# A change to a kernel

A Trainium2 kernel in raw Bass. Each change is traced through the code before it is run; then its result is given, and at the end why.

## The inputs

From the reference program:

~~~python
D_MODEL = 1024
BATCH = 1
SEQ = 256
DEPTH = 2
DEC_BATCH = 1
DEC_SEQ = 64
PAST_LEN = 128
CHUNK = 64
WINDOW = 128
HEAD_DIM = 64
SWA_HEADS = 8
SWA_KV_HEADS = 2
FOX_HEADS = 8
D_FF = 2816
CONV_W = 3
ROPE_THETA = 10000.0
Q_BLOCK = 128
LN_EPS = 1e-5
NEG = -1e30
ALPHA = (2.0 * DEPTH) ** 0.25
BETA = (8.0 * DEPTH) ** -0.25
SWA_Q = SWA_HEADS * HEAD_DIM
SWA_KV = SWA_KV_HEADS * HEAD_DIM
FOX_W = FOX_HEADS * HEAD_DIM
SIZES = [SWA_Q, SWA_KV, SWA_KV, FOX_W, FOX_W, FOX_W, FOX_HEADS, D_MODEL, D_MODEL]
SPLIT_AT = [int(v) for v in np.cumsum(SIZES)[:-1]]
D_IN = int(sum(SIZES))
V_COLS = [(SWA_Q + SWA_KV, SWA_Q + 2 * SWA_KV), (SWA_Q + 2 * SWA_KV + 2 * FOX_W, SWA_Q + 2 * SWA_KV + 3 * FOX_W)]
SCALE = HEAD_DIM ** -0.5
kernel_name = 'hybrid_swa_sink_fox_convffn_stream_step'
_drawn_inputs = setup_inputs
def setup_inputs(seed: int = 0) -> dict:
    key = jax.random.key(seed)
    ks = jax.random.split(key, 32)
    f32 = jnp.float32
    nrm = lambda k, shape, s: jax.random.normal(k, shape, f32) * s
    swa_rows = min(WINDOW, PAST_LEN)
    col_scale = jnp.ones((D_IN,), f32)
    for lo, hi in V_COLS:
        col_scale = col_scale.at[lo:hi].set(BETA)
    return {
        'x_prompt': nrm(ks[0], (BATCH, SEQ, D_MODEL), 1.0),
        'x_sample': nrm(ks[1], (DEC_BATCH, DEC_SEQ, D_MODEL), 1.0),
        'cache_swa_k': nrm(ks[2], (DEPTH, DEC_BATCH, swa_rows, SWA_KV_HEADS, HEAD_DIM), 1.0),
        'cache_swa_v': nrm(ks[3], (DEPTH, DEC_BATCH, swa_rows, SWA_KV_HEADS, HEAD_DIM), 1.0),
        'cache_fox_k': nrm(ks[4], (DEPTH, DEC_BATCH, PAST_LEN, FOX_HEADS, HEAD_DIM), 1.0),
        'cache_fox_v': nrm(ks[5], (DEPTH, DEC_BATCH, PAST_LEN, FOX_HEADS, HEAD_DIM), 1.0),
        'cache_fox_logf': jax.nn.log_sigmoid(1.0 + nrm(ks[6], (DEPTH, DEC_BATCH, PAST_LEN, FOX_HEADS), 1.0)),
        'state_conv': nrm(ks[7], (DEPTH, DEC_BATCH, CONV_W - 1, D_FF), 1.0),
        'w_in': nrm(ks[8], (DEPTH, D_MODEL, D_IN), D_MODEL ** -0.5) * col_scale,
        'b_f': 1.0 + nrm(ks[9], (DEPTH, FOX_HEADS), 0.1),
        'attn_sink': nrm(ks[10], (DEPTH, SWA_HEADS), 0.1),
        'w_pa': nrm(ks[11], (DEPTH, SWA_Q, D_MODEL), SWA_Q ** -0.5),
        'w_pb': nrm(ks[12], (DEPTH, FOX_W, D_MODEL), FOX_W ** -0.5),
        'w_o': nrm(ks[13], (DEPTH, D_MODEL, D_MODEL), D_MODEL ** -0.5) * BETA,
        'ln1_g': 1.0 + nrm(ks[14], (DEPTH, D_MODEL), 0.02),
        'ln1_b': nrm(ks[15], (DEPTH, D_MODEL), 0.02),
        'w_gate': nrm(ks[16], (DEPTH, D_MODEL, D_FF), D_MODEL ** -0.5),
        'w_up': nrm(ks[17], (DEPTH, D_MODEL, D_FF), D_MODEL ** -0.5) * BETA,
        'conv_w': nrm(ks[18], (DEPTH, CONV_W, D_FF), CONV_W ** -0.5),
        'conv_b': nrm(ks[19], (DEPTH, D_FF), 0.01),
        'w_down': nrm(ks[20], (DEPTH, D_FF, D_MODEL), D_FF ** -0.5) * BETA,
        'ln2_g': 1.0 + nrm(ks[21], (DEPTH, D_MODEL), 0.02),
        'ln2_b': nrm(ks[22], (DEPTH, D_MODEL), 0.02),
    }
def setup_inputs(seed=0):
    import zlib
    import numpy as np
    out = dict(_drawn_inputs(seed))
    spreads = {}
    factors = {'cache_fox_k': 4.098,
     'cache_fox_v': 2.743,
     'cache_fox_logf': 8.0,
     'state_conv': 3.173,
     'attn_sink': 64.0,
     'conv_b': 35.562}
    for name, (base, spread) in spreads.items():
        noise = np.random.default_rng([zlib.crc32(name.encode()), seed]).standard_normal(out[name].shape)
        drawn = base * np.exp(spread * noise) if base else spread * noise
        out[name] = __import__('jax').numpy.asarray(drawn.astype(out[name].dtype))
    for name, factor in factors.items():
        out[name] = (out[name] * factor).astype(out[name].dtype)
    return out
~~~

## The kernel

This version passes the check below. Parts that the changes do not touch are left out, as marked.

~~~python
from contextlib import ExitStack
import numpy as np
import concourse.bass as bass
from concourse import mybir
P = 128
F32, F32R, BF16 = mybir.dt.float32, mybir.dt.float32r, mybir.dt.bfloat16
ALU = mybir.AluOpType
ACT = mybir.ActivationFunctionType
AX = mybir.AxisListType
DM, TP, TS, DEPTH, PAST = 1024, 256, 64, 2, 128
HD, DFF, CONV = 64, 2816, 3
CHUNK = 64
ALPHA = (2.0 * DEPTH) ** 0.25
SCALE = HD ** -0.5
# ... lines 15 to 17 left out
TOK = TP + TS
KC = DM // P
FT = DFF // P
KEYS = TOK + PAST
KV = 10
NH = 8
PAIRS = 8
C_QA, C_KA, C_VA, C_QB, C_KB, C_VB, C_F, C_GA, C_GB = 0, 512, 640, 768, 1280, 1792, 2304, 2312, 3336
P_STATE, P_CW, P_CB = 0, 2 * FT, 5 * FT
P_LN1G = 6 * FT
P_LN1B, P_LN2G, P_LN2B = P_LN1G + KC, P_LN1G + 2 * KC, P_LN1G + 3 * KC
P_ALL = P_LN1G + 4 * KC
ROWS_A = 5 * FT
ROWS_B = P_ALL - ROWS_A
CF_ID, CF_ROT, CF_MEAN, CF_COS, CF_SIN = 0, 128, 256, 384, 384 + TOK
CF_ALL = CF_SIN + TOK
CB_ID, CB_FOX, CB_SWA, CB_SMP, CB_SEL, CB_SELS = 0, 128, 512, 896, 1088, 1088 + NH * P
CB_ALL = CB_SELS + 4 * P
SLOTS = 4
# ... lines 37 to 59 stand in the diff
    n = 1
    while u + n < NU and UNITS[u + n] is None:
        n += 1
    return n
TILES = []
for _u in UNITS:
    if _u is None:
        continue
    if _u[0] == "pab":
# ... lines 69 to 72 left out
TILE = {t: n for n, t in enumerate(TILES)}
BY_SCALAR = ("forget", "ka", "va", "qa", "kb", "vb", "qb", "ga", "gb", "gate")
COPIED = {t: n + 1 for n, t in enumerate([t for t in TILES if t[0] in BY_SCALAR])}
N_COPIED = len(COPIED)
def last_unit(tile):
    kind, i = tile
    return AT[("pab", i)] if kind in ("pa", "pb") else AT[("down", i, 2)] if kind == "down" else AT[tile]
# ... lines 80 to 88 stand in the diff
at_unit(5, "rope", 2)
at_unit(5, "logft", 0)
at_unit(5, "kv", 0)
at_unit(5, "kv", 1)
# ... lines 93 to 114 stand in the diff
    USES.append(None)
USE = {u: n for n, u in enumerate(USES) if u}
KV_TILES = [("ka", 0), ("va", 0)] + [("kb", t) for t in range(4)] + [("vb", t) for t in range(4)]
LANDED_INPUTS = 14
# ... lines 119 to 150 left out
def build(nc, A, O):
    (y_prompt, y_sample, p_swa_k, p_swa_v, p_fox_k, p_fox_v, p_logf, p_conv,
     s_swa_k, s_swa_v, s_fox_k, s_fox_v, s_logf, s_conv) = O
    with ExitStack() as ctx:
        def sb(name, shape, dt=F32):
            return ctx.enter_context(nc.sbuf_tensor(name, shape, dt))
        def sem(name):
            return ctx.enter_context(nc.semaphore(name))
# ... lines 159 to 161 left out
        xT = sb("xT", [P, KC, TOK])
        act_hi = sb("act_hi", [P, KC, TOK], F32R)
        act_lo = sb("act_lo", [P, KC, TOK], F32R)
        arena0 = (nc.sbuf_base + 31) // 32 * 32
        sb("arena", [P, 2 * FT * TOK])
        def within(name, first, shape, dt=F32):
# ... lines 168 to 174 left out
        kv = within("kv", 3 * PAIRS * TOK + 5 * KEYS, [P, 3, KV * P])
        assert 3 * PAIRS * TOK + 5 * KEYS + 3 * KV * P <= 2 * FT * TOK
        gates = sb("gates", [P, 2 * KC, TOK])
        kcache = sb("kcache", [P, 5 * P])
# ... lines 179 to 183 left out
        par = sb("par", [P, P_ALL])
# ... lines 185 to 200 left out
        roped_a = sb("roped_a", [P, TOK])
        roped_b = sb("roped_b", [P, TOK])
        probs = sb("probs", [P, 2, 960])
        probs_t = sb("probs_t", [P, 3, 3 * P])
        nmax = sb("nmax", [P, PAIRS, 5])
        den = sb("den", [P, PAIRS, 5])
        sink_e = sb("sink_e", [P, 4, 5])
        rden = sb("rden", [P, PAIRS, 5])
        EXT = TOK + 4
        a_ext = sb("a_ext", [P, 2, EXT])
        conv = sb("conv", [P, 2, EXT - 2])
        hf = stage
# ... lines 213 to 220 stand in the diff
        mean_w = cf[:, CF_MEAN:CF_MEAN + P]
        cos, sin = cf[:, CF_COS:CF_COS + TOK], cf[:, CF_SIN:CF_SIN + TOK]
        id16 = cb[:, CB_ID:CB_ID + P]
        cb_wide = kv[:].rearrange("p a b -> p (a b)")[:, 0:CB_ALL]
        masks_in = sem("masks_in")
        constants_in = sem("constants_in")
        landed = [sem(f"landed{i}") for i in range(SLOTS)]
        inputs_in = sem("inputs_in")
        hi_made, lo_made = sem("hi_made"), sem("lo_made")
        unit_used = sem("unit_used")
        copied = sem("copied")
        a_gated, b_gated = sem("a_gated"), sem("b_gated")
        spare_done = sem("spare_done")
        cache_turned, logf_turned = sem("cache_turned"), sem("logf_turned")
        params_ready = sem("params_ready")
        x_copied = sem("x_copied")
        x_hi_made, x_split = sem("x_hi_made"), sem("x_split")
        z_ready, log_ready, logf_ready, f_ready = sem("z_ready"), sem("log_ready"), sem("logf_ready"), sem("f_ready")
        roped = sem("roped")
        kv_turned = sem("kv_turned")
        max_ready, exp_done, sink_done, probs_ready = (sem("max_ready"), sem("exp_done"), sem("sink_done"),
                                                       sem("probs_ready"))
# ... lines 243 to 249 stand in the diff
        gelu_done, h_ready, h_hi_made, h_split = sem("gelu_done"), sem("h_ready"), sem("h_hi_made"), sem("h_split")
        tail_copied, tails_turned = sem("tail_copied"), sem("tails_turned")
        y_copied = sem("y_copied")
        rows_free = sem("rows_free")
        kv_stored, logf_stored, conv_stored, stored = (sem("kv_stored"), sem("logf_stored"), sem("conv_stored"),
                                                       sem("stored"))
        set_once = sem("set_once")
        act_chain, dve_chain = sem("act_chain"), sem("dve_chain")
        gate_pass = sem("gate_pass")
        def n(l, k, per):
            return l * per + k
        def unit_n(l, u):
            return l * NU + u
        def released(l, key):
            kind, i = key
            return {"params": (params_ready, n(l, 1, 1)), "cache": (cache_turned, n(l, i + 1, 2)),
                    "rope": (roped, n(l, i + 1, 5)), "logft": (logf_turned, n(l, 1, 1)),
                    "kv": (kv_turned, n(l, i + 1, KV)), "tails": (tails_turned, n(l, 1, 1)),
# ... lines 268 to 275 stand in the diff
                return copied, n(l, COPIED[tile], N_COPIED)
            return {"pa": (a_gated, n(l, i + 1, KC)), "pb": (b_gated, n(l, i + 1, KC)),
                    "wo": (r_ready, n(l, i + 1, 2 * KC)), "down": (r_ready, n(l, KC + i + 1, 2 * KC)),
                    "up": (h_ready, n(l, i + 1, FT))}[kind]
        per_slot = [0] * SLOTS
        landed_at = []
        for u in range(NU):
            if UNITS[u]:
# ... lines 284 to 288 left out
        def spare(l, key):
            return bank[4 + USE[key] % 4], FIRST + n(l, USE[key] + 1, N_USES)
# ... lines 291 to 295 left out
        def _(sp):
# ... lines 297 to 302 left out
            with sp.Fori(0, DEPTH) as l:
                for u in range(NU):
# ... lines 305 to 326 left out
                    else:
                        w, c0 = {"ka": ("w_in", C_KA), "va": ("w_in", C_VA), "kb": ("w_in", C_KB),
# ... lines 329 to 333 left out
        def _(pool):
# ... lines 335 to 337 left out
            with pool.Fori(0, DEPTH) as l:
# ... lines 339 to 358 left out
                def store_kv(dst_p, dst_s, f0, nf, window_only):
# ... lines 360 to 364 left out
                    else:
                        pool.dma_start(dst_p[l, 0].rearrange("(t p) h d -> p t (h d)", p=P),
                                       kv[:, 0:2, cols]).then_inc(kv_stored, 16)
                        pool.dma_start(dst_s[l, 0].rearrange("t h d -> t (h d)"),
                                       kv[0:TS, 2, cols]).then_inc(kv_stored, 16)
# ... lines 370 to 380 left out
                pool.sem_inc(rows_free, 1)
# ... lines 382 to 384 left out
            pool.wait_ge(kv_stored, 16 * STORES_KV * DEPTH)
            pool.wait_ge(logf_stored, 32 * DEPTH)
            pool.wait_ge(conv_stored, 32 * DEPTH)
            pool.wait_ge(stored, 16 * (2 * DEPTH + 2))
        @block.tensor
        def _(pe):
            def claim(l, key):
                at = USE[key]
                if at >= 4:
                    pe.wait_ge(*released(l, USES[at - 4]))
                return bank[4 + at % 4]
            def claim_tile(l, tile):
                at = TILE[tile]
                if at >= 4:
                    pe.wait_ge(*tile_released(l, TILES[at - 4]))
                return bank[at % 4]
            def products(out, slot, n_chunks, hi, lo, k0, begin, end, ready=None, c0=0):
                for c in range(n_chunks):
                    if ready:
                        ready(k0 + c)
                    wh, wl = w_hi[:, slot, c0 + c, :], w_lo[:, slot, c0 + c, :]
                    pe.matmul(out, wh, hi[:, k0 + c, :], start=begin and c == 0, stop=False)
# ... lines 407 to 420 stand in the diff
                        pe.wait_ge(fresh[0], fresh[1](k))
                if kind == "pab":
                    for part, k0 in (("pa", 0), ("pb", 4)):
                        out = claim_tile(l, (part, i))
                        mm = products(out[:, 0:TOK], slot, 4, o_hi, o_lo, k0, True, True, ready, c0=k0)
                elif kind == "down":
                    k0, k1 = DOWN_CHUNKS[c]
                    out = claim_tile(l, ("down", i)) if c == 0 else bank[TILE[("down", i)] % 4]
                    mm = products(out[:, 0:TOK], slot, k1 - k0, h_hi, h_lo, k0, c == 0, c == 2, ready)
                else:
                    out = claim_tile(l, (kind, i))
                    mm = products(out[:, 0:TOK], slot, KC, act_hi, act_lo, 0, True, True, ready)
                mm.then_inc(unit_used, credit(u))
            def done(mm):
                mm.then_inc(spare_done, 1)
            def turned(out, src):
                rows, cols = src.shape
                if cols == P:
                    return pe.transpose(out, src, id32[0:rows, 0:rows])
                return pe.matmul(out, src, id32[0:rows, 0:rows], start=True, stop=True)
            def settled():
                pe.sem_inc(gate_pass, 1)
            def step(l, kind, i):
                if kind == "params":
                    pe.wait_ge(inputs_in, 16 * n(l, LANDED_INPUTS, LANDED_INPUTS))
                    b = claim(l, ("params", 0))
                    turned(b[:, 0:ROWS_A], rows_a[:])
                    done(turned(b[:, ROWS_A:P_ALL], rows_b[:]))
                elif kind == "cache" and i == 0:
                    b = claim(l, ("cache", 0))
                    for t in range(4):
                        mm = turned(b[:, t * P:(t + 1) * P], kcache[:, (t + 1) * P:(t + 2) * P])
                    done(mm)
                elif kind == "cache":
                    b = claim(l, ("cache", 1))
                    turned(b[:, 0:P], kcache[:, 0:P])
                    done(turned(b[0:NH, P:2 * P], lf_cache[:]))
                elif kind == "rope":
                    b = claim(l, ("rope", i))
# ... lines 460 to 463 left out
                elif kind == "logft":
# ... lines 465 to 467 left out
                    for t in range(3):
                        w = P if t < 2 else TS
                        mm = turned(b[0:w, t * NH:(t + 1) * NH], logf[:, t * P:t * P + w])
                    done(mm)
                elif kind == "kv":
# ... lines 473 to 479 left out
                    for t in range(3):
                        w = P if t < 2 else TS
                        mm = turned(b[0:w, t * P:(t + 1) * P], src[:, t * P:t * P + w])
# ... lines 483 to 485 left out
                elif kind == "turn":
                    pe.wait_ge(probs_ready, n(l, i + 1, PAIRS))
                    pr = probs[:, i % 2, :]
                    for hd in range(2):
                        b = claim(l, (f"t{hd}", i))
                        for k in range(3):
                            c0 = 3 * P * hd + k * P
                            mm = turned(b[:, k * P:(k + 1) * P], pr[:, c0:c0 + P])
                        done(mm)
                    b = claim(l, ("t2", i))
                    turned(b[:, 0:P], pr[:, 6 * P + TS:6 * P + TS + PAST])
# ... lines 497 to 513 stand in the diff
                    done(turned(b[0:4 * FT, 0:P], tails[:]))
            def scores(l, p):
                fox = p >= 4
                if fox:
                    pe.wait_ge(f_ready, n(l, 1, 1))
                    pe.wait_ge(copied, n(l, COPIED[("qb", p - 4)], N_COPIED))
# ... lines 520 to 536 left out
                for hd in range(2):
                    rows = slice(hd * HD, (hd + 1) * HD)
                    mm = pe.matmul(b[rows, 0:TS + PAST], qT[rows, p, TP:TOK], k[rows, TP:KEYS],
                                   start=True, stop=not fox)
                if fox:
                    pe.matmul(b[:, 0:TS + PAST], cb[0:72, CB_SELS + (p - 4) * P:CB_SELS + (p - 3) * P],
                              fparts[:, 3 * P:3 * P + TS + PAST], start=False, stop=False)
                    mm = pe.matmul(b[:, 0:TS + PAST], id16, cb[:, CB_SMP:CB_SMP + TS + PAST], start=False, stop=True)
                done(mm)
            def values(l, p):
# ... lines 547 to 553 left out
                for hd in range(2):
# ... lines 555 to 566 left out
                    mm = pe.matmul(b[rows, TP:TOK], kv[0:TS, 2, v],
                                   probs_t[0:TS, 2, P + hd * TS:P + (hd + 1) * TS], start=False, stop=True,
                                   skip_group_check=True)
                done(mm)
            pe.wait_ge(constants_in, 48)
            for o in range(KC):
                if o >= 4:
                    pe.wait_ge(x_copied, o - 3)
                for t in range(3):
                    w = P if t < 2 else TS
# ... lines 577 to 584 stand in the diff
            pe.wait_ge(x_split, DEPTH * 2 * KC + KC)
            for k in range(6):
                t, half = k // 2, k % 2
                w = P if t < 2 else TS
                if k >= 4:
                    pe.wait_ge(y_copied, k - 3)
                for c in range(4):
                    mm = turned(bank[4 + k % 4][0:w, c * P:(c + 1) * P], xT[:, 4 * half + c, t * P:t * P + w])
                done(mm)
        @block.scalar
        def _(act):
            sc = nc.scalar
            chain = [0]
            def link(ins):
                chain[0] += 1
                ins.then_inc(act_chain, 1)
                act.wait_ge(act_chain, chain[0])
            def hi_part(l, u):
                kind, _, c = UNITS[u]
                slot = u % SLOTS
                act.wait_ge(landed[slot], n(l, landed_at[u], per_slot[slot]))
                act.wait_ge(unit_used, unit_n(l, u + 1))
                w = width(u)
                sc.copy(w_hi[:, slot, :, :].rearrange("p c e -> p (c e)")[:, 0:w],
                        raw[:, slot, 0:w]).then_inc(hi_made, credit(u))
            def tile_wait(l, tile):
                act.wait_ge(unit_used, SLOTS + unit_n(l, last_unit(tile) + 1))
                return bank[TILE[tile] % 4]
            def after(l, u):
                kind, i, c = UNITS[u]
                if kind == "forget":
                    b = tile_wait(l, ("forget", 0))
                    act.wait_ge(inputs_in, 16 * n(l, LANDED_INPUTS, LANDED_INPUTS))
                    sc.activation(fz[:], b[0:NH, 0:TOK], ACT.Identity, bias=b_f[:]).then_inc(copied, 1)
                elif kind in ("qa", "qb"):
                    b = tile_wait(l, (kind, i))
                    sc.activation(qT[:, i + (4 if kind == "qb" else 0), :], b[:, 0:TOK], ACT.Copy,
                                  scale=SCALE).then_inc(copied, 1)
# ... lines 623 to 633 left out
                elif kind in ("ga", "gb"):
                    b = tile_wait(l, (kind, i))
                    sc.activation(gates[:, i + (KC if kind == "gb" else 0), :], b[:, 0:TOK], ACT.Tanh,
                                  scale=0.5).then_inc(copied, 1)
                elif kind == "pab":
                    act.wait_ge(m_ready, n(l, i + 1, KC))
                    sc.activation(act_hi[:, i, :], merged_a[:, i % 2, :], ACT.Copy, scale=0.5).then_inc(m_hi_made, 1)
                elif kind == "gate":
                    b = tile_wait(l, ("gate", i))
# ... lines 643 to 646 left out
                    sc.copy(e[:, 4 + TP:4 + TOK], b[:, TP:TOK]).then_inc(copied, 1)
                    act.wait_ge(copied, n(l, COPIED[("gate", i)], N_COPIED))
                    act.wait_ge(history_set, n(l, i + 1, FT))
                    act.wait_ge(params_ready, n(l, 1, 1))
                    sc.activation(conv[:, i % 2, :], e[:, 2:4 + TOK], ACT.Identity,
                                  bias=par[:, P_CB + i:P_CB + i + 1],
                                  scale=par[:, P_CW + 2 * FT + i:P_CW + 2 * FT + i + 1]).then_inc(conv_begun, 1)
                    if i > 0:
                        h_part(l, i - 1)
                elif kind == "up":
                    act.wait_ge(conv_done, n(l, i + 1, FT))
# ... lines 658 to 663 stand in the diff
                    act.wait_ge(kv_stored, 16 * n(l, STORES_KV, STORES_KV))
                sc.copy(h_hi[:, j, :], hf[:, j % 2, :]).then_inc(h_hi_made, 1)
            def step(l, kind, i):
                if kind == "logf":
                    act.wait_ge(copied, n(l, COPIED[("forget", 0)], N_COPIED))
                    link(sc.activation(fe[:], fz[:], ACT.Abs))
                    link(sc.activation(fe[:], fe[:], ACT.Exp, scale=-1.0))
                    sc.activation(fe[:], fe[:], ACT.Ln, bias=1.0).then_inc(log_ready, 1)
                elif kind == "scores":
                    pr = probs[:, i % 2, :]
                    for g, (key, c0, w) in enumerate(GROUPS):
                        b, v = spare(l, (f"s{key}", i))
                        src = b[:, c0:c0 + w]
                        if g == 0:
                            act.wait_ge(max_ready, n(l, i + 1, PAIRS))
                            if i >= 2:
                                act.wait_ge(spare_done, spare(l, ("t2", i - 2))[1])
                        at = 3 * P * key + c0
                        ins = sc.activation(pr[:, at:at + w], src, ACT.Exp, bias=nmax[:, i, g:g + 1],
                                            accum_out=den[:, i, g:g + 1])
                        if g in (1, 3, 4):
                            ins.then_inc(exp_done, 1)
                    if i < 4:
                        sc.activation(sink_e[:, i, :], sink_e[:, i, :], ACT.Exp).then_inc(sink_done, 1)
                elif kind == "turn":
                    if i > 0:
                        act.wait_ge(spare_done, spare(l, ("o", i - 1))[1])
                    b, v = spare(l, ("t0", i))
                    act.wait_ge(spare_done, v)
                    sc.copy(probs_t[:, 0, :], b[:, 0:3 * P]).then_inc(turned_act, 1)
                    b, v = spare(l, ("t2", i))
                    act.wait_ge(spare_done, v)
                    sc.copy(probs_t[:, 2, 0:P], b[:, 0:P])
                    sc.copy(probs_t[0:TS, 2, P:2 * P], b[0:TS, P:2 * P]).then_inc(turned_act, 1)
                elif kind == "values":
# ... lines 699 to 731 stand in the diff
                        step(l, kind, i)
        @block.vector
        def _(dve):
            ve = nc.vector
            chain = [0]
            def link(ins):
                chain[0] += 1
                ins.then_inc(dve_chain, 1)
                dve.wait_ge(dve_chain, chain[0])
            def lo_part(l, u):
                slot = u % SLOTS
                dve.wait_ge(hi_made, unit_n(l, u + credit(u)))
                w = width(u)
                hi = w_hi[:, slot, :, :].rearrange("p c e -> p (c e)")[:, 0:w]
                ve.tensor_tensor(w_lo[:, slot, :, :].rearrange("p c e -> p (c e)")[:, 0:w], raw[:, slot, 0:w],
                                 hi.bitcast(F32), ALU.subtract).then_inc(lo_made, credit(u))
            def tile_wait(l, tile):
                dve.wait_ge(unit_used, SLOTS + unit_n(l, last_unit(tile) + 1))
                return bank[TILE[tile] % 4]
            def after(l, u):
                kind, i, c = UNITS[u]
                if kind == "pab":
                    b = tile_wait(l, ("pa", i))
# ... lines 755 to 758 left out
                    ve.scalar_tensor_tensor(ma, g, 1.0, b[:, 0:TOK], ALU.add, ALU.mult).then_inc(a_gated, 1)
                    b = tile_wait(l, ("pb", i))
                    gb = gates[:, KC + i, :]
                    ve.scalar_tensor_tensor(gb, gb, 1.0, b[:, 0:TOK], ALU.add, ALU.mult).then_inc(b_gated, 1)
                    dve.wait_ge(b_gated, n(l, i + 1, KC))
                    ve.tensor_tensor(ma, ma, gb, ALU.add).then_inc(m_ready, 1)
                    dve.wait_ge(m_hi_made, n(l, i + 1, KC))
# ... lines 766 to 774 stand in the diff
                        history(l, 0)
                    if i + 1 < FT:
                        history(l, i + 1)
                    dve.wait_ge(conv_begun, n(l, i + 1, FT))
# ... lines 779 to 781 left out
                    link(ve.scalar_tensor_tensor(cv, e[:, 1:3 + TOK], par[:, P_CW + FT + i:P_CW + FT + i + 1], cv,
                                                 ALU.mult, ALU.add))
                    ve.scalar_tensor_tensor(cv, e[:, 0:2 + TOK], par[:, P_CW + i:P_CW + i + 1], cv, ALU.mult,
                                            ALU.add).then_inc(conv_done, 1)
                    if i > 0:
                        h_part(l, i - 1)
                elif kind == "up":
                    b = tile_wait(l, ("up", i))
# ... lines 790 to 792 left out
                        dve.wait_ge(h_split, n(l, i - 1, FT))
                    ve.tensor_tensor(h[:, 0:TP], cv[:, 0:TP], b[:, 0:TP], ALU.mult)
                    ve.tensor_tensor(h[:, TP:TOK], cv[:, TP + 2:TOK + 2], b[:, TP:TOK],
# ... lines 796 to 801 stand in the diff
                ve.tensor_copy(a_ext[:, j % 2, TP + 2:TP + 4],
                               par[:, P_STATE:P_STATE + 2 * FT].rearrange("p (r j) -> p r j", r=2)[:, :, j])\
                    .then_inc(history_set, 1)
            def h_part(l, j):
                dve.wait_ge(h_hi_made, n(l, j + 1, FT))
                ve.tensor_tensor(h_lo[:, j, :], hf[:, j % 2, :], h_hi[:, j, :].bitcast(F32),
                                 ALU.subtract).then_inc(h_split, 1)
            def step(l, kind, i):
                if kind == "params":
                    b, v = spare(l, ("params", 0))
                    dve.wait_ge(spare_done, v)
                    ve.tensor_copy(par[:], b[:, 0:P_ALL]).then_inc(params_ready, 1)
# ... lines 814 to 818 left out
                elif kind == "cache" and i == 0:
                    b, v = spare(l, ("cache", 0))
                    dve.wait_ge(spare_done, v)
# ... lines 822 to 867 left out
                elif kind == "scores":
                    for g, (key, c0, w) in enumerate(GROUPS):
# ... lines 870 to 872 left out
                        ins = ve.tensor_reduce(nmax[:, i, g:g + 1], b[:, c0:c0 + w], AX.X, ALU.max, negate=True)
                    if i < 4:
# ... lines 875 to 877 left out
                        ins = ve.tensor_tensor(sink_e[:, i, :], sink5[:, i, :], nmax[:, i, :], ALU.add)
                    ins.then_inc(max_ready, 1)
                elif kind == "soften":
                    dve.wait_ge(exp_done, n(l, 3 * i + 3, 3 * PAIRS))
# ... lines 882 to 885 left out
                    for g, (key, c0, w) in enumerate(GROUPS):
                        pr = probs[:, i % 2, 3 * P * key + c0:3 * P * key + c0 + w]
                        ins = ve.tensor_scalar(pr, pr, rden[:, i, g:g + 1], None, ALU.mult)
                    ins.then_inc(probs_ready, 1)
                elif kind == "turn":
                    if i > 0:
                        dve.wait_ge(spare_done, spare(l, ("o", i - 1))[1])
                    b, v = spare(l, ("t1", i))
                    dve.wait_ge(spare_done, v)
                    ve.tensor_copy(probs_t[:, 1, :], b[:, 0:3 * P]).then_inc(turned_dve, 1)
                elif kind == "values":
                    b, v = spare(l, ("o", i))
                    dve.wait_ge(o_hi_made, n(l, i + 1, PAIRS))
# ... lines 899 to 922 stand in the diff
                elif kind == "tails":
                    b, v = spare(l, ("tails", 0))
                    dve.wait_ge(spare_done, v)
                    dve.wait_ge(rows_free, n(l, 1, 1))
                    ve.tensor_copy(tails_t[:], b[0:4 * FT, 0:P]).then_inc(tails_turned, 1)
            dve.sem_inc(lo_made, SLOTS)
            dve.sem_inc(unit_used, SLOTS)
            dve.sem_inc(o_split, 1)
            dve.sem_inc(rows_free, 1)
# ... lines 932 to 934 left out
            ve.memset(eps_t[:], EPS).then_inc(set_once, 1)
            dve.wait_ge(masks_in, 16)
            ve.tensor_copy(cb[:], cb_wide).then_inc(set_once, 1)
            for o in range(KC):
                dve.wait_ge(spare_done, o + 1)
                ve.tensor_copy(xT[:, o, :], bank[4 + o % 4][:, 0:TOK]).then_inc(x_copied, 1)
            for o in range(KC):
# ... lines 942 to 957 stand in the diff
                        step(l, kind, i)
            for k in range(6):
                t, half = k // 2, k % 2
                w = P if t < 2 else TS
                dve.wait_ge(spare_done, FIRST + DEPTH * N_USES + k + 1)
                ve.tensor_copy(xin[0:w, t, half * 512:(half + 1) * 512], bank[4 + k % 4][0:w, :]).then_inc(y_copied, 1)
OUTS = [(1, TP, DM), (1, TS, DM),
        (DEPTH, 1, 128, 2, HD), (DEPTH, 1, 128, 2, HD), (DEPTH, 1, TP, NH, HD), (DEPTH, 1, TP, NH, HD),
# ... lines 966 to 968 left out
def kernel(**inputs):
# ... lines 970 to 978 left out
    for k, shape in enumerate(OUTS):
        O.append(nc.dram_tensor(f"out_{k}", shape, F32, kind="ExternalOutput").ap())
# ... lines 981 to 983 left out
~~~

## The check

Each version is built for the chip and then run in the instruction-level simulator with its race detector on. The run must end, and the outputs must be finite and agree with the reference within bounds. A version can fail by a data race, a semaphore race, a deadlock, NaN or inf, wrong values, a read of memory that it has not written, or a refusal by the build. The simulator fills memory that was never written with NaN and refuses most reads of bytes that still belong to an earlier tile.

## Change 1, to the kernel above

~~~diff
--- before.py
+++ after.py
@@ -37,23 +37,23 @@
 def unit_list():
     units = [("forget", 0, KC), ("ka", 0, KC), ("va", 0, KC)]
     units += [("qa", t, KC) for t in range(4)]
-    units += [("kb", t, KC) for t in range(4)] + [("vb", t, KC) for t in range(4)] + [("qb", t, KC) for t in range(4)]
+    units += [("kb", t, KC) for t in range(4)] + [None]
+    units += [("vb", t, KC) for t in range(4)] + [("qb", t, KC) for t in range(4)]
     for o in range(KC):
         units += [("ga", o, KC), ("gb", o, KC)]
     units += [("pab", o, KC) for o in range(KC)] + [("wo", o, KC) for o in range(KC)]
-    while len(units) % SLOTS:
-        units.append(None)
     for j in range(FT):
         units += [("gate", j, KC), ("up", j, KC)]
     for o in range(KC):
         units += [("down", o, 0), ("down", o, 1), ("down", o, 2)]
-    while len(units) % SLOTS:
-        units.append(None)
+    assert len(units) % SLOTS == 0
     return units
 UNITS = unit_list()
 NU = len(UNITS)
+AHEAD = 3
 DOWN_CHUNKS = [(0, 8), (8, 15), (15, FT)]
 AT = {u[:2] + ((u[2],) if u[0] == "down" else ()): n for n, u in enumerate(UNITS) if u}
+GROUPED = {AT[("forget", 0)]: 3, AT[("gate", 0)]: 3}
 def unit_dmas(u):
     return {"qa": 2, "pab": 3}.get(UNITS[u][0], 1)
 def credit(u):
@@ -80,9 +80,10 @@
 SCHEDULE = {}
 def at_unit(u, *step):
     SCHEDULE.setdefault(u, []).append(step)
-at_unit(0, "params", 0)
-at_unit(0, "cache", 0)
-at_unit(0, "cache", 1)
+TOP = -1
+at_unit(TOP, "cache", 0)
+at_unit(TOP, "cache", 1)
+at_unit(TOP, "params", 0)
 at_unit(1, "logf", 0)
 at_unit(3, "rope", 0)
 at_unit(4, "rope", 1)
@@ -93,22 +94,25 @@
 at_unit(6, "rope", 3)
 at_unit(7, "rope", 4)
 for _t in range(8):
-    at_unit(9 + _t, "kv", 2 + _t)
+    at_unit(9 + _t + (_t >= 4), "kv", 2 + _t)
 for _p in range(PAIRS):
     _a = 8 + 3 * _p
     at_unit(_a, "scores", _p)
     at_unit(_a + 1, "soften", _p)
     at_unit(_a + 2, "turn", _p)
     at_unit(_a + 4, "values", _p)
+at_unit(AT[("wo", 1)], "shift", 0)
+at_unit(AT[("down", 1, 2)], "shift", 1)
 at_unit(AT[("wo", KC - 1)], "norm", 0)
 at_unit(AT[("down", 7, 2)], "norm", 1)
 at_unit(AT[("down", 0, 1)], "tails", 0)
 USES = []
-for _u in range(NU):
+for _u in range(TOP, NU):
     for _s, _i in SCHEDULE.get(_u, []):
         USES += [(k, _i) for k in {"logf": (), "soften": (), "scores": ("s0", "s1", "s2"), "turn": ("t0", "t1", "t2"),
                                    "values": ("o",), "norm": ("mean", "var")}.get(_s, (_s,))]
 N_USES = len(USES)
+FROM_SHIFTED = 3
 FIRST = KC
 LAST = 6
 while len(USES) % 4:
@@ -213,8 +217,10 @@
         tails = sb("tails", [P, 4 * FT])
         tails_t = sb("tails_t", [4 * FT, P])
         merged_a = probs_t[:].rearrange("p a b -> p (a b)")[:, 0:2 * TOK].rearrange("p (a b) -> p a b", a=2)
-        spread, rstd = roped_a, roped_b
-        eps_t = sb("eps_t", [P, 1])
+        vectors = probs[:].rearrange("p a b -> p (a b)").rearrange("p (k t) -> p k t", t=TOK)
+        shift, sum_q, sum_sq, mean_q, mean_sq, spread = [vectors[:, k, :] for k in range(6)]
+        rstd = roped_b
+        eps_t, warm = sb("eps_t", [P, 1]), sb("warm", [P, 1])
         xin = gates[:].rearrange("p a b -> p (a b)")[:, 0:3 * DM].rearrange("p (t d) -> p t d", t=3)
         bank = [ctx.enter_context(nc.psum_tensor(f"bank{i}", [P, 512], F32)) for i in range(8)]
         id32, rot = cf[:, CF_ID:CF_ID + P], cf[:, CF_ROT:CF_ROT + P]
@@ -243,7 +249,9 @@
         turned_act, turned_dve = sem("turned_act"), sem("turned_dve")
         o_hi_made, o_split = sem("o_hi_made"), sem("o_split")
         m_ready, m_hi_made, m_split = sem("m_ready"), sem("m_hi_made"), sem("m_split")
-        r_ready, centred, squared = sem("r_ready"), sem("centred"), sem("squared")
+        r_ready, shift_ready, shifted, squared = sem("r_ready"), sem("shift_ready"), sem("shifted"), sem("squared")
+        summed, mean_copied, var_ready = sem("summed"), sem("mean_copied"), sem("var_ready")
+        centred = sem("centred")
         spread_ready, scaled = sem("spread_ready"), sem("scaled")
         history_set, gate_copied, conv_begun, conv_done = (sem("history_set"), sem("gate_copied"), sem("conv_begun"),
                                                            sem("conv_done"))
@@ -268,8 +276,8 @@
                     "s0": (exp_done, n(l, 3 * i + 1, 3 * PAIRS)), "s1": (exp_done, n(l, 3 * i + 2, 3 * PAIRS)),
                     "s2": (exp_done, n(l, 3 * i + 3, 3 * PAIRS)), "t0": (turned_act, n(l, 2 * i + 1, 2 * PAIRS)),
                     "t1": (turned_dve, n(l, i + 1, PAIRS)), "t2": (turned_act, n(l, 2 * i + 2, 2 * PAIRS)),
-                    "o": (o_split, n(l, i + 1, PAIRS) + 1), "mean": (centred, n(l, KC * i + KC, 2 * KC)),
-                    "var": (spread_ready, n(l, i + 1, 2))}[kind]
+                    "o": (o_split, n(l, i + 1, PAIRS) + 1), "shift": (shift_ready, n(l, i + 1, 2)),
+                    "mean": (mean_copied, n(l, i + 1, 2)), "var": (var_ready, n(l, i + 1, 2))}[kind]
         def tile_released(l, tile):
             kind, i = tile
             if kind in BY_SCALAR:
@@ -407,14 +415,22 @@
                     pe.matmul(out, wh, lo[:, k0 + c, :], start=False, stop=False)
                     mm = pe.matmul(out, wl, hi[:, k0 + c, :], start=False, stop=end and c == n_chunks - 1)
                 return mm
+            def group(l, u0, count):
+                pe.wait_ge(lo_made, unit_n(l, u0 + count) + SLOTS)
+                split_n = KC if UNITS[u0][0] == "gate" else 0
+                outs = [claim_tile(l, UNITS[u][:2])[:, 0:TOK] for u in range(u0, u0 + count)]
+                for c in range(KC):
+                    pe.wait_ge(x_split, n(l, split_n + c + 1, 2 * KC))
+                    for k, out in enumerate(outs):
+                        mm = products(out, (u0 + k) % SLOTS, 1, act_hi, act_lo, c, c == 0, c == KC - 1, c0=c)
+                        if c == KC - 1:
+                            mm.then_inc(unit_used, 1)
             def unit(l, u):
                 kind, i, c = UNITS[u]
                 slot = u % SLOTS
                 pe.wait_ge(lo_made, unit_n(l, u + 1) + SLOTS)
-                fresh = {("forget", 0): (x_split, lambda k: n(l, k + 1, 2 * KC)),
-                         ("pab", 0): (o_split, lambda k: n(l, k + 1, PAIRS) + 1),
+                fresh = {("pab", 0): (o_split, lambda k: n(l, k + 1, PAIRS) + 1),
                          ("wo", 0): (m_split, lambda k: n(l, k + 1, KC)),
-                         ("gate", 0): (x_split, lambda k: n(l, KC + k + 1, 2 * KC)),
                          ("down", 0): (h_split, lambda k: n(l, k + 1, FT))}.get((kind, i))
                 def ready(k):
                     if fresh:
@@ -497,17 +513,20 @@
                     done(turned(b[0:TS, P:2 * P], pr[:, 6 * P:6 * P + TS]))
                 elif kind == "values":
                     values(l, i)
+                elif kind == "shift":
+                    pe.wait_ge(r_ready, n(l, KC * i + 1, 2 * KC))
+                    b = claim(l, ("shift", i))
+                    done(pe.matmul(b[:, 0:TOK], mean_w, gates[:, 0, :], start=True, stop=True))
                 elif kind == "norm":
-                    b = claim(l, ("mean", i))
-                    for o in range(KC):
-                        pe.wait_ge(r_ready, n(l, KC * i + o + 1, 2 * KC))
-                        mm = pe.matmul(b[:, 0:TOK], mean_w, gates[:, o, :], start=(o == 0), stop=(o == KC - 1))
-                    done(mm)
-                    b = claim(l, ("var", i))
-                    for o in range(KC):
-                        pe.wait_ge(squared, n(l, KC * i + o + 1, 2 * KC))
-                        mm = pe.matmul(b[:, 0:TOK], mean_w, gates[:, KC + o, :], start=(o == 0), stop=(o == KC - 1))
-                    done(mm)
+                    pe.wait_ge(summed, n(l, i + 1, 2))
+                    mean = claim(l, ("mean", i))[:, 0:TOK]
+                    square = claim(l, ("var", i))[:, 0:TOK]
+                    pe.matmul(mean, mean_w, sum_q, start=True, stop=False)
+                    pe.matmul(square, mean_w, sum_sq, start=True, stop=False)
+                    pe.wait_ge(r_ready, n(l, KC * i + KC, 2 * KC))
+                    done(pe.matmul(mean, mean_w, gates[:, KC - 1, :], start=False, stop=True))
+                    pe.wait_ge(squared, n(l, KC * i + KC, 2 * KC))
+                    done(pe.matmul(square, mean_w, gates[:, 2 * KC - 1, :], start=False, stop=True))
                 elif kind == "tails":
                     pe.wait_ge(tail_copied, n(l, 2 * FT, 2 * FT))
                     b = claim(l, ("tails", 0))
@@ -577,8 +596,12 @@
                     mm = turned(bank[4 + o % 4][:, t * P:t * P + w], xin[0:w, t, o * P:(o + 1) * P])
                 done(mm)
             with pe.Fori(0, DEPTH) as l:
+                for kind, i in SCHEDULE[TOP]:
+                    step(l, kind, i)
                 for u in range(NU):
-                    if UNITS[u]:
+                    if u in GROUPED:
+                        group(l, u, GROUPED[u])
+                    elif UNITS[u] and not any(u0 < u < u0 + GROUPED[u0] for u0 in GROUPED):
                         unit(l, u)
                     for kind, i in SCHEDULE.get(u, []):
                         step(l, kind, i)
@@ -658,6 +681,15 @@
                     sc.activation(conv[:, i % 2, :], conv[:, i % 2, :], ACT.Gelu_apprx_tanh).then_inc(gelu_done, 1)
                 elif kind == "down" and i == 0 and c == 0:
                     h_part(l, FT - 1)
+                elif kind == "wo" or (kind == "down" and c == 2):
+                    square(l, 0 if kind == "wo" else 1, i)
+            def square(l, norm, o):
+                for k in range(FROM_SHIFTED) if o == FROM_SHIFTED - 1 else (o,) if o >= FROM_SHIFTED else ():
+                    if k < FROM_SHIFTED:
+                        act.wait_ge(shifted, n(l, norm + 1, 2))
+                    else:
+                        act.wait_ge(r_ready, n(l, KC * norm + k + 1, 2 * KC))
+                    sc.activation(gates[:, KC + k, :], gates[:, k, :], ACT.Square).then_inc(squared, 1)
             def h_part(l, j):
                 act.wait_ge(h_ready, n(l, j + 1, FT))
                 if j == 0:
@@ -699,33 +731,43 @@
                     b, v = spare(l, ("o", i))
                     act.wait_ge(spare_done, v)
                     sc.copy(o_hi[:, i, :], b[:, 0:TOK]).then_inc(o_hi_made, 1)
+                elif kind == "shift":
+                    b, v = spare(l, ("shift", i))
+                    act.wait_ge(spare_done, v)
+                    sc.activation(shift, b[:, 0:TOK], ACT.Copy, scale=float(KC)).then_inc(shift_ready, 1)
+                    sc.activation(warm[:], eps_t[:], ACT.Sqrt)
                 elif kind == "norm":
-                    for o in range(KC):
-                        act.wait_ge(centred, n(l, KC * i + o + 1, 2 * KC))
-                        sc.activation(gates[:, KC + o, :], gates[:, o, :], ACT.Square).then_inc(squared, 1)
-                    b, v = spare(l, ("var", i))
+                    b, v = spare(l, ("mean", i))
                     act.wait_ge(spare_done, v)
-                    sc.activation(spread[:], b[:, 0:TOK], ACT.Sqrt, bias=eps_t[:]).then_inc(spread_ready, 1)
+                    sc.copy(mean_q, b[:, 0:TOK]).then_inc(mean_copied, 1)
+                    act.wait_ge(var_ready, n(l, i + 1, 2))
+                    sc.activation(spread, spread, ACT.Sqrt, bias=eps_t[:]).then_inc(spread_ready, 1)
                     g0, b0 = (P_LN1G, P_LN1B) if i == 0 else (P_LN2G, P_LN2B)
                     for o in range(KC):
                         act.wait_ge(scaled, n(l, KC * i + o + 1, 2 * KC))
-                        sc.activation(act_hi[:, o, :], gates[:, KC + o, :], ACT.Identity,
-                                      bias=par[:, b0 + o:b0 + o + 1],
-                                      scale=par[:, g0 + o:g0 + o + 1]).then_inc(x_hi_made, 1)
+                        for out in (xT[:, o, :], act_hi[:, o, :]):
+                            ins = sc.activation(out, gates[:, KC + o, :], ACT.Identity,
+                                                bias=par[:, b0 + o:b0 + o + 1], scale=par[:, g0 + o:g0 + o + 1])
+                        ins.then_inc(x_hi_made, 1)
             act.wait_ge(set_once, 4)
             for o in range(KC):
                 act.wait_ge(x_copied, o + 1)
                 sc.copy(act_hi[:, o, :], xT[:, o, :]).then_inc(x_hi_made, 1)
+            for u in range(AHEAD):
+                hi_part(0, u)
             with act.Fori(0, DEPTH) as l:
                 act.wait_ge(x_hi_made, KC * (2 * l + 1))
                 act.sem_inc(gate_pass, 1)
                 act.sem_clear(act_chain)
                 chain[0] = 0
-                hi_part(l, 0)
-                hi_part(l, 1)
+                for kind, i in SCHEDULE[TOP]:
+                    step(l, kind, i)
                 for u in range(NU):
-                    if u + 2 < NU and UNITS[u + 2]:
-                        hi_part(l, u + 2)
+                    if u + AHEAD >= NU:
+                        with act.If(l < DEPTH - 1):
+                            hi_part(l + 1, u + AHEAD - NU)
+                    elif UNITS[u + AHEAD]:
+                        hi_part(l, u + AHEAD)
                     if UNITS[u]:
                         after(l, u)
                     for kind, i in SCHEDULE.get(u, []):
@@ -766,9 +808,7 @@
                     ve.scalar_tensor_tensor(act_lo[:, i, :], ma, 0.5, act_hi[:, i, :].bitcast(F32), ALU.mult,
                                             ALU.subtract).then_inc(m_split, 1)
                 elif kind == "wo" or (kind == "down" and c == 2):
-                    b = tile_wait(l, (kind, i))
-                    ve.scalar_tensor_tensor(gates[:, i, :], xT[:, i, :], ALPHA, b[:, 0:TOK], ALU.mult,
-                                            ALU.add).then_inc(r_ready, 1)
+                    norm_tile(l, kind, 0 if kind == "wo" else 1, i)
                 elif kind == "gate":
                     e, cv = a_ext[:, i % 2, :], conv[:, i % 2, :]
                     if i == 0:
@@ -796,6 +836,32 @@
                                      ALU.mult).then_inc(h_ready, 1)
                 elif kind == "down" and i == 0 and c == 0:
                     h_part(l, FT - 1)
+            def norm_tile(l, kind, norm, o):
+                b = tile_wait(l, (kind, o))
+                if o < FROM_SHIFTED:
+                    ve.scalar_tensor_tensor(gates[:, o, :], xT[:, o, :], ALPHA, b[:, 0:TOK], ALU.mult,
+                                            ALU.add).then_inc(r_ready, 1)
+                else:
+                    ve.tensor_tensor(gates[:, o, :], gates[:, o, :], b[:, 0:TOK], ALU.add).then_inc(r_ready, 1)
+                if o == FROM_SHIFTED - 1:
+                    dve.wait_ge(shift_ready, n(l, norm + 1, 2))
+                    dve.wait_ge(r_ready, n(l, KC * norm + o + 1, 2 * KC))
+                    first = gates[:, 0:FROM_SHIFTED, :]
+                    ve.tensor_tensor(first, first, shift.unsqueeze(1).to_broadcast([P, FROM_SHIFTED, TOK]),
+                                     ALU.subtract).then_inc(shifted, 1)
+                if FROM_SHIFTED - 1 <= o < KC - 1:
+                    link(ve.scalar_tensor_tensor(gates[:, o + 1, :], xT[:, o + 1, :], ALPHA, shift, ALU.mult,
+                                                 ALU.subtract))
+                for k in {3: (1,), 4: (2, 3), 5: (4,), 6: (5, 6)}.get(o, ()):
+                    dve.wait_ge(squared, n(l, KC * norm + k + 1, 2 * KC))
+                    if k >= FROM_SHIFTED:
+                        dve.wait_ge(r_ready, n(l, KC * norm + k + 1, 2 * KC))
+                    ve.tensor_tensor(sum_q, gates[:, 0, :] if k == 1 else sum_q, gates[:, k, :], ALU.add)
+                    ins = ve.tensor_tensor(sum_sq, gates[:, KC, :] if k == 1 else sum_sq, gates[:, KC + k, :], ALU.add)
+                    if k < KC - 2:
+                        link(ins)
+                    else:
+                        ins.then_inc(summed, 1)
             def history(l, j):
                 if j >= 2:
                     dve.wait_ge(conv_done, n(l, j - 1, FT))
@@ -899,24 +965,25 @@
                     ve.tensor_tensor(o_lo[:, i, :], b[:, 0:TOK], o_hi[:, i, :].bitcast(F32),
                                      ALU.subtract).then_inc(o_split, 1)
                 elif kind == "norm":
-                    b, v = spare(l, ("mean", i))
+                    dve.wait_ge(mean_copied, n(l, i + 1, 2))
+                    link(ve.tensor_tensor(mean_sq, mean_q, mean_q, ALU.mult))
+                    b, v = spare(l, ("var", i))
                     dve.wait_ge(spare_done, v)
-                    for o in range(KC):
-                        ve.tensor_tensor(gates[:, o, :], gates[:, o, :], b[:, 0:TOK],
-                                         ALU.subtract).then_inc(centred, 1)
+                    ve.tensor_tensor(spread, b[:, 0:TOK], mean_sq, ALU.subtract).then_inc(var_ready, 1)
+                    def centre(o):
+                        ve.tensor_tensor(gates[:, o, :], gates[:, o, :], mean_q, ALU.subtract).then_inc(centred, 1)
+                    centre(0)
                     dve.wait_ge(spread_ready, n(l, i + 1, 2))
-                    link(ve.reciprocal(rstd[:], spread[:]))
-                    g0, b0 = (P_LN1G, P_LN1B) if i == 0 else (P_LN2G, P_LN2B)
+                    link(ve.reciprocal(rstd[:], spread))
                     def lo(o):
                         dve.wait_ge(x_hi_made, KC + n(l, KC * i + o + 1, 2 * KC))
                         ve.tensor_tensor(act_lo[:, o, :], xT[:, o, :], act_hi[:, o, :].bitcast(F32),
                                          ALU.subtract).then_inc(x_split, 1)
                     for o in range(KC):
-                        t = gates[:, KC + o, :]
-                        ve.tensor_tensor(t, gates[:, o, :], rstd[:], ALU.mult).then_inc(scaled, 1)
-                        dve.wait_ge(scaled, n(l, KC * i + o + 1, 2 * KC))
-                        link(ve.tensor_scalar(xT[:, o, :], t, par[:, g0 + o:g0 + o + 1], par[:, b0 + o:b0 + o + 1],
-                                              ALU.mult, ALU.add))
+                        dve.wait_ge(centred, n(l, KC * i + o + 1, 2 * KC))
+                        ve.tensor_tensor(gates[:, KC + o, :], gates[:, o, :], rstd[:], ALU.mult).then_inc(scaled, 1)
+                        if o + 1 < KC:
+                            centre(o + 1)
                         if o > 0:
                             lo(o - 1)
                     lo(KC - 1)
@@ -942,16 +1009,21 @@
                 dve.wait_ge(x_hi_made, o + 1)
                 ve.tensor_tensor(act_lo[:, o, :], xT[:, o, :], act_hi[:, o, :].bitcast(F32),
                                  ALU.subtract).then_inc(x_split, 1)
+            for u in range(AHEAD):
+                lo_part(0, u)
             with dve.Fori(0, DEPTH) as l:
                 dve.wait_ge(x_split, KC * (2 * l + 1))
                 dve.sem_inc(gate_pass, 1)
                 dve.sem_clear(dve_chain)
                 chain[0] = 0
-                lo_part(l, 0)
-                lo_part(l, 1)
+                for kind, i in SCHEDULE[TOP]:
+                    step(l, kind, i)
                 for u in range(NU):
-                    if u + 2 < NU and UNITS[u + 2]:
-                        lo_part(l, u + 2)
+                    if u + AHEAD >= NU:
+                        with dve.If(l < DEPTH - 1):
+                            lo_part(l + 1, u + AHEAD - NU)
+                    elif UNITS[u + AHEAD]:
+                        lo_part(l, u + AHEAD)
                     if UNITS[u]:
                         after(l, u)
                     for kind, i in SCHEDULE.get(u, []):
~~~

### Trace

1. The diff, in order.
- `unit_list`: one None moves to index 11. `AHEAD = 3` and `GROUPED` are new.
- Schedule: `TOP = -1` now holds `cache 0`, `cache 1`, `params`, replacing unit 0's `params`, `cache 0`, `cache 1`. The later kv steps shift by one, and `shift` steps are added.
- `vectors` views over `probs`; new `warm`.
- Semaphores `shift_ready`, `shifted`, `summed`, `mean_copied`, `var_ready`; matching `released` entries.
- PE: `group`; `fresh` loses forget and gate; new `shift` and `norm`; TOP steps before the units.
- Scalar: `square`, `shift`, a `norm` that also writes `xT`, and split work three units ahead, crossing layers under `If`.
- Vector: `norm_tile`, new `norm`, and the same lookahead.

2. Unit count. 3+4+4+1+4+4 = 20, +16 = 36, +8 `pab` = 44, +8 `wo` = 52, +44 = 96, +24 = 120. 120 % 4 is 0, so the assert holds. Unit 10 has credit 2. `hi_part(l, 15)` waits for 16 = 4 + 12 completed, which unit 10's double credit gives. Slots stay consistent.

3. Could `group` deadlock? At u0 = 0 it needs `lo_made` 3 + 4 = 7. The vector engine adds 4, then `lo_part(0, 0..2)` before the loop gives 3. At u0 = 52 it needs unit 54 split. `hi_part(54)` is issued at u = 51 and needs `unit_used` 55 = 4 + 51, so units 0..50 done, before unit 51's own result. Tiles 59, 60, 61 claim on `wo` 4, 5, 6. No cycle appears.

4. Cross-layer split. At u = 117, `hi_part(l + 1, 0)` waits for 120l + 121, meaning 117 units of this layer done (0..116), and slot 0 was last used by 116. At u = 119 it takes next-layer unit 2 and needs 0..118. Both engines use the same condition. These waits line up.

5. `probs` views: 2 * 960 = 1920 = 6 * 320, an exact fit. Scalar writes `shift` at unit 45. The last `turn` is at unit 31, and scalar already waited for its `t2`, so the PE reads are over. In the next layer scalar overwrites them at `scores`, after waiting for every `scaled`, which follows the vector reads. Closed by `scaled`.

6. New norm sums. o = 3 adds k = 1; o = 4 adds 2 and 3; o = 5 adds 4; o = 6 adds 5 and 6, where k = 6 increments `summed`. PE adds tile 7 to both. Squares 0..2 wait for `shifted`, squares 3..7 for `r_ready`. The vector engine waits for `squared` before each sum and links each one. The shift cancels in the variance and in q - mean. `scale=float(KC)` makes shift 8 times the product of `mean_w`; whatever it is, it is subtracted from all eight tiles. The arithmetic holds.

7. `xT` written by scalar. Both activations end in `ins.then_inc(x_hi_made, 1)` on the second, and `lo(o)` waits for it before reading `xT`. The old reader of `xT`, `norm_tile`, precedes `scaled`. Ordered.

8. TOP steps on PE: what orders the reads of `kcache`? Formerly the first step of unit 0 was `params`, opening with `pe.wait_ge(inputs_in, 16 * n(l, LANDED_INPUTS, LANDED_INPUTS))`, i.e. 224 in layer 0 and 448 in layer 1. PE then ran `cache 0` behind it. The new order is `cache 0`, `cache 1`, `params`. The printed body of `cache 0` is `b = claim(l, ("cache", 0))` and four `turned(..., kcache[...])`; `cache 1` reads `kcache[:, 0:P]` and `lf_cache`. Neither waits for a load. `claim` gives `USE` 0 and 1, below 4, so it waits for nothing. Before the loop PE waits only for `constants_in` 48 and `x_copied` up to 4. The per-layer load lines are left out, but the only printed PE wait for layer inputs is the one that now comes third. So the transposes of `kcache` stand unordered against the DMA that fills it. The Trainium skill on DMA states that data is known to have landed only when the completion semaphore has its full increment.

9. The same place in layer 1, seen from PSUM. Uses: 3 + 5 rope + 1 + 10 kv + 56 attention + 1 tails + 2 shift + 4 norm = 82. Norm 1 owns the last two: mean is 80 (bank 4 + 80 % 4 = `bank[4]`), var is 81 (`bank[5]`). `cache 0` in the next pass is use 0, again `bank[4]`; `cache 1` is `bank[5]`. What stops PE from writing `bank[4]` before scalar's `sc.copy(mean_q, b[:, 0:TOK])` has read it? Formerly unit 0 ran first and waited on `x_split`, which follows the whole norm. Now the order after the last norm matmul is: next pass, TOP steps, then `group` with its `x_split` wait. `claim` for use 0 adds no wait.

10. Does something else close step 9? Between the mean matmul's increment of `spare_done` and `cache 0`, PE waits only for `squared` of tile 7, which scalar issues before `norm`, so it says nothing about the copy of the mean. The vector read of `bank[5]`, `ve.tensor_tensor(spread, b[:, 0:TOK], mean_sq, ALU.subtract)`, waits for `mean_copied` and a linked multiply after it, so it is later still. PE can be transposing into both banks meanwhile. The Trainium skill on PSUM says that a TensorE write and another engine's access to one bank and quadrant collide even at different addresses. Nothing printed orders these.

11. Other kinds of failure. An early layer 0 read could also meet bytes that have not landed, which would be NaN, but that depends on DMA timing: PE does eight chunks of x transposes first. The missing order exists on every schedule. The later `params` wait cannot protect reads already issued.

12. Weighing. Grouping, lookahead, the shifted norm and the aliases of `probs` close. Moving the cache transposes ahead of both the `inputs_in` wait and the `x_split` wait leaves two unordered pairs: `kcache`/`lf_cache` against their loads, and `bank[4]`/`bank[5]` against the norm's readers. The first is met in layer 0, the second is certain to be unordered at the layer boundary. The forecast is a data race, with an unwritten read as the less likely first report.

Verdict before the run: it fails with a data race (chance of passing: 6 in 100).

### Result

The version failed with a data race.

~~~text
RaceCondition: Single-core race (core 0)
READ(kcache) without proper synchronization with prior op WRITE(kcache) that updates inputs_in to 192, but this READ only waited on inputs_in >= 0. The prior op is SDMA packets on SWDGE queue 0 (qPoolDynamic) engines 0,1,2,3,4,5,6,7,8,9,10,11,12,13,14,15 (#11 on engine 0).
Prior Instruction I-1141 :  PL DMACopy out=[dt.float32@kcache_set+128:[[640, 128], [1, 512]], R64[Pool_bcreg0_lo:Pool_bcreg0_hi]] in=[dt.float32@in_cache_fox_k_set:R[Pool_tmp_1139][[512, 128], [1, 512]], R64[Pool_bcreg0_lo:Pool_bcreg0_hi]] queue=qPoolDynamic mode=Copy oob_is_err=True cce_op=AluOpType.bypass single_packet=False ant_dge_precooked=False  update:S[inputs_in]+=16
Current Instruction I-1242 :  PE Matmult out=[dt.float32@bank4_set:[[512, 128], [1, 128]]] in=[dt.float32@cf_set:[[1024, 128], [1, 128]], dt.float32@kcache_set+128:[[640, 128], [1, 128]]] start_tensor_calc=True stop_tensor_calc=True is_transpose=True tile_size=(128, 128) tile_position=(0, 0) 
  Fil
~~~

## Trying a fix

Step 8's fault: the PE read of `kcache` into `bank4` waited for `inputs_in` 0; Pool's DMA reaches 192. `params` must lead. Step 9's bank fault needs `var_ready`; layer 0's banks also need `x_copied` 8, where PE waited for only 4. These waits keep the early steps.

~~~diff
--- before.py
+++ after.py
@@ -82,7 +82,7 @@
     SCHEDULE.setdefault(u, []).append(step)
 TOP = -1
+at_unit(TOP, "params", 0)
 at_unit(TOP, "cache", 0)
 at_unit(TOP, "cache", 1)
-at_unit(TOP, "params", 0)
 at_unit(1, "logf", 0)
 at_unit(3, "rope", 0)
@@ -596,5 +596,7 @@
                     mm = turned(bank[4 + o % 4][:, t * P:t * P + w], xin[0:w, t, o * P:(o + 1) * P])
                 done(mm)
+            pe.wait_ge(x_copied, KC)
             with pe.Fori(0, DEPTH) as l:
+                pe.wait_ge(var_ready, n(l, 0, 2))
                 for kind, i in SCHEDULE[TOP]:
                     step(l, kind, i)
~~~

The `inputs_in` wait now precedes all three input transposes. `x_copied` 8 frees the spare banks in layer 0; `var_ready` 2 covers both norm readers at the boundary, since the vector engine waits for `mean_copied` first. Neither wait needs a later PE result, so no printed cycle appears. The remaining risk is a fault in the left-out load gating or the crossing split work that this first race hid. Chance of passing: 80 in 100.

The patched version passed the check.

The run confirms the three added orders together, in the simulator and not on a chip; no run tested either new wait alone. The patch cures the fault and keeps the early steps, giving up only the order with `params` last. "`params` must lead" is false: its `inputs_in` wait could instead open `cache 0`. "also need `x_copied` 8" is one too many: `bank[4]` to `bank[6]` need 7. "All three input transposes" are three steps, which make eight `turned` calls.

## Why change 1 failed

The race report shows the missing order, and the Trainium skill on DMA gives the rule: of the values of a DMA's semaphore, only the full increment shows that its data has landed. Before the change, PE's program order put the wait in `params` ahead of both cache steps. The spare banks were protected by unit 0, whose `x_split` waits came before every spare step of a layer. Their rule is that a bank may be rewritten only after its last reader has finished, and `claim` enforces it only from use 4 on. A chip could be harmed too, since nothing keeps PE from transposing bytes that have not landed.

The trace in hindsight. The forecast was right, and step 8 decided it with the reordered `inputs_in` wait. Step 6 is false in "links each one": only the `sum_sq` adds for k = 1 to 5 are linked, and k = 6 raises `summed`. The second fault of steps 9 and 10, not run alone, follows from the printed lines; in the patched version PE waits for `var_ready` 2 before layer 1's first spare step. The trace missed the same gap in layer 0: PE waited for `x_copied` up to 4, while x chunks 4 to 6 are read from `bank[4]` to `bank[6]`. The added `pe.wait_ge(x_copied, KC)` closes it. The failing result settles only the `kcache` pair.

To carry over. When steps are reordered or hoisted ahead of a unit, list each wait that the old first step and that unit carried, for loads and for PSUM banks, and check that the new first step still follows them in every layer, the first included.
